# A change to a kernel

A Trainium2 kernel in Tile. Each change is traced through the code before it is run; then its result is given, and at the end why.

## The inputs

From the reference program:

~~~python
D_MODEL = 1024
BATCH = 1
SEQ = 1024
DEPTH = 1
MEM_LEN = 256
M_HEADS = 4
M_DQK = 128
M_DV = 256
CHUNK = 128
CONV_K = 4
D_HEADS = 8
D_HD = 64
D_DV = 2 * D_HD
Q_BLOCK = 128
C_HEADS = 4
C_DQK = 128
C_DV = 256
D_FF = 4 * D_MODEL
N_BRANCH = 3
EPS = 1e-6
M_QK_W = M_HEADS * M_DQK
M_V_W = M_HEADS * M_DV
D_Q_W = D_HEADS * 2 * D_HD
D_V_W = D_HEADS * D_DV
C_Q_W = C_HEADS * C_DQK
C_V_W = C_HEADS * C_DV
IN_SPLIT_SIZES = (M_QK_W, M_QK_W, M_V_W, M_HEADS, M_HEADS, M_V_W, D_Q_W, D_Q_W, D_V_W, C_Q_W)
IN_COLS = sum(IN_SPLIT_SIZES)
kernel_name = 'hybrid_mlstm_diffattn_memxattn_block'
_drawn_inputs = setup_inputs
def setup_inputs(seed: int = 0) -> dict:
    key = jax.random.key(seed)
    ks = iter(jax.random.split(key, 40))
    def nrm(shape, scale):
        return scale * jax.random.normal(next(ks), shape, jnp.float32)
    def gain(shape):
        return 1.0 + nrm(shape, 0.02)
    L = DEPTH
    return {
        'x': nrm((BATCH, SEQ, D_MODEL), 1.0),
        'mem': nrm((BATCH, MEM_LEN, D_MODEL), 1.0),
        'norm_mix_g': gain((L, D_MODEL)),
        'w_in': nrm((L, D_MODEL, IN_COLS), D_MODEL ** -0.5),
        'b_igate': nrm((L, M_HEADS), 0.1),
        'b_fgate': jnp.linspace(3.0, 6.0, M_HEADS, dtype=jnp.float32)[None, :] + nrm((L, M_HEADS), 0.1),
        'conv_w': nrm((L, CONV_K, 2 * M_QK_W), CONV_K ** -0.5),
        'conv_b': nrm((L, 2 * M_QK_W), 0.02),
        'm_norm_g': gain((L, M_V_W)),
        'dq_norm_g': gain((L, D_HD)),
        'dk_norm_g': gain((L, D_HD)),
        'lam_q1': nrm((L, D_HD), 0.1),
        'lam_k1': nrm((L, D_HD), 0.1),
        'lam_q2': nrm((L, D_HD), 0.1),
        'lam_k2': nrm((L, D_HD), 0.1),
        'subln_g': gain((L, D_DV)),
        'cq_norm_g': gain((L, C_DQK)),
        'ck_norm_g': gain((L, C_DQK)),
        'mem_norm_g': gain((L, D_MODEL)),
        'w_mem_kv': nrm((L, D_MODEL, C_Q_W + C_V_W), D_MODEL ** -0.5),
        'w_gate': nrm((L, D_MODEL, N_BRANCH * D_MODEL), D_MODEL ** -0.5),
        'b_gate': nrm((L, N_BRANCH * D_MODEL), 0.02),
        'w_proj_m': nrm((L, M_V_W, D_MODEL), M_V_W ** -0.5),
        'w_proj_d': nrm((L, D_V_W, D_MODEL), D_V_W ** -0.5),
        'w_proj_c': nrm((L, C_V_W, D_MODEL), C_V_W ** -0.5),
        'w_out': nrm((L, D_MODEL, D_MODEL), D_MODEL ** -0.5),
        'norm_mlp_g': gain((L, D_MODEL)),
        'w_up': nrm((L, D_MODEL, D_FF), D_MODEL ** -0.5),
        'w_down': nrm((L, D_FF, D_MODEL), D_FF ** -0.5),
    }
def setup_inputs(seed=0):
    import zlib
    import numpy as np
    out = dict(_drawn_inputs(seed))
    spreads = {}
    factors = {'norm_mix_g': 2.979,
     'b_igate': 64.0,
     'conv_b': 61.391,
     'm_norm_g': 46.861,
     'dq_norm_g': 6.212,
     'dk_norm_g': 6.11,
     'lam_k2': 3.673,
     'subln_g': 34.201,
     'cq_norm_g': 8.0,
     'ck_norm_g': 8.0,
     'mem_norm_g': 8.0,
     'b_gate': 8.0,
     'norm_mlp_g': 8.98}
    for name, (base, spread) in spreads.items():
        noise = np.random.default_rng([zlib.crc32(name.encode()), seed]).standard_normal(out[name].shape)
        drawn = base * np.exp(spread * noise) if base else spread * noise
        out[name] = __import__('jax').numpy.asarray(drawn.astype(out[name].dtype))
    for name, factor in factors.items():
        out[name] = (out[name] * factor).astype(out[name].dtype)
    return out
~~~

## The kernel

This version passes the check below. Parts that the changes do not touch are left out, as marked.

~~~python
import math
from contextlib import ExitStack, contextmanager
import numpy as np
import concourse.bass as bass
import concourse.tile as tile
from concourse import mybir
from concourse.masks import make_identity
F32 = mybir.dt.float32
F32R = mybir.dt.float32r
AF = mybir.ActivationFunctionType
ALU = mybir.AluOpType
AX = mybir.AxisListType
PSUM = bass.MemoryType.PSUM
P = 128
D = 1024
S = 1024
NT = 8
NK = 8
EPS = 1e-6
NEG = -1.0e30
# ... lines 21 to 27 stand in the diff
    def __init__(self, enter, name):
        self.pools = [enter(name=f"{name}{i}", bufs=1, space=PSUM) for i in range(8)]
    def tile(self, shape, dt, tag, name):
        return self.pools[int(tag[-1])].tile(shape, dt, tag=tag, name=name)
def line(pool, shape, dt, tag, name):
    if len(shape) > 2 or shape[1] % 32 == 0:
        return pool.tile(shape, dt, tag=tag, name=name)
    return pool.tile([shape[0], -(-shape[1] // 32) * 32], dt, tag=tag, name=name)[:, 0 : shape[1]]
class Ring:
    def __init__(self, pools):
        self.pools, self.i = pools, -1
    def tile(self, *a, **k):
        self.i += 1
        return self.pools[self.i % len(self.pools)].tile(*a, **k)
class InOrder:
    def __init__(self, tc, eng):
        self.tc, self.eng = tc, eng
    def __getattr__(self, n):
        f = getattr(self.eng, n)
        def g(*a, **k):
            return self.tc.keep_in_program_order(f(*a, **k))
        return g
class Layer:
    def __init__(self, tc, a, out):
        self.tc, self.nc, self.a, self.out = tc, tc.nc, a, out
        self.V, self.A, self.S = tc.nc.vector, tc.nc.scalar, tc.nc.sync
        self.gw, self.graw, self.gate_n, self.gdone = [], {}, 0, 0
        self.n = 0
    def name(self, s):
        self.n += 1
        return f"{s}_{self.n}"
    pinned, defer = False, None
    nmm, kmm = 0, 2
    def pin(self, ins):
        if self.pinned:
            self.tc.keep_in_program_order(ins)
    def mm(self, out, l, r, start, stop):
        self.pin(self.nc.tensor.matmul(out, l, r, start=start, stop=stop))
    def transpose(self, out, x):
        self.pin(self.nc.tensor.transpose(out, x, self.ident))
    def other_tile(self):
        return self.pmm.tile([P, 512], F32, tag=f"mm{1 - self.nmm}", name=self.name("pr"))
    def po_tile(self):
        return self.ptp.tile([P, 512], F32, tag="tp", name=self.name("po"))
    def split2(self, hi, lo, src):
        self.A.copy(hi, src)
        low = lambda: self.V.tensor_sub(lo, src, f32(hi))
        if self.defer is None:
            low()
        else:
            self.defer.append(low)
    def split(self, hi, lo, src, scale=None):
        nc = self.nc
        if scale is None:
            nc.scalar.copy(hi, src)
            nc.vector.tensor_sub(lo, src, f32(hi))
        else:
            nc.scalar.activation(hi, src, AF.Copy, scale=scale)
            nc.vector.scalar_tensor_tensor(out=lo, in0=src, scalar=scale, in1=f32(hi), op0=ALU.mult, op1=ALU.subtract)
    def mm3(self, out, l, r, first, last):
        mm = self.mm
        mm(out, l[0], r[0], start=first, stop=False)
        mm(out, l[0], r[1], start=False, stop=False)
        mm(out, l[1], r[0], start=False, stop=last)
    @contextmanager
    def rings(self, *spec):
        with ExitStack() as c:
            yield [
                Ring([c.enter_context(self.tc.tile_pool(name=f"{n}{i}", bufs=1)) for i in range(k)]) for n, k in spec
            ]
    def rsqrt_mean(self, r, ss, width, n):
        g = self.nc.gpsimd
        g.tensor_scalar(r, ss, 1.0 / width, EPS, op0=ALU.mult, op1=ALU.add)
        g.tensor_tensor(out=r, in0=r, in1=self.mhalf[:, 0:n], op=ALU.pow)
    def load_w(self, src, n, kper):
        nc = self.nc
        nk = src.shape[1]
        out = []
        for k0 in range(0, nk, kper):
            raw = self.rp.tile([P, kper * n], F32, tag="raw", name=self.name("raw"))
# ... lines 108 to 117 left out
        return self.ptp.tile([P, 512], F32, tag="tp", name=self.name("tp"))
# ... lines 119 to 143 left out
    def consts(self, tmp):
# ... lines 145 to 149 left out
        raw = tmp.tile([P, P], F32, name="vraw")
# ... lines 151 to 160 left out
        self.dv = cp.tile([P, 40], F32, name="dv")
        d = self.dv
# ... lines 163 to 181 left out
            r = self.rp.tile([P, kper * n], F32, tag="raw", name=self.name("raw"))
# ... lines 183 to 202 left out
    def phase_x(self, kv, tmp):
# ... lines 204 to 351 left out
        d = self.dv
# ... lines 353 to 367 left out
    def branch_c(self, pool, room):
# ... lines 369 to 374 left out
        def stream():
# ... lines 376 to 391 left out
            for _ in range(32):
                next(self.gates)
# ... lines 394 to 411 left out
            V.scalar_tensor_tensor(out=mx[:, 4:8], in0=mx[:, 0:4], scalar=-1.0, in1=r4, op0=ALU.mult, op1=ALU.mult)
            pr[t] = [sc, mx]
        def exps(t):
            sc, mx = pr[t]
            r4 = Q[t][1]
            pe = pool.tile([P, D], F32, tag="cpe", name=self.name("cpe"))
            for h in range(4):
                s = slice(h * 256, (h + 1) * 256)
                A.activation(
                    pe[:, s], sc[:, s], AF.Exp, bias=mx[:, 4 + h : 5 + h], scale=r4[:, h : h + 1],
                    accum_out=mx[:, 8 + h : 9 + h],
                )
            pr[t] = [pe, mx]
        def probs(t):
            pe, mx = pr[t]
            V.reciprocal(mx[:, 8:12], mx[:, 8:12])
            p4 = pe.rearrange("p (h m) -> p h m", h=4)
            e = V if t == NT - 1 else nc.gpsimd
            e.tensor_mul(p4, p4, mx[:, 8:12].unsqueeze(2).broadcast_to([P, 4, 256]))
        def ptr(hf, h, j):
            pt = self.tp_tile()
            for i in range(4):
                c = h * 256 + j * P
                self.transpose(pt[:, i * P : (i + 1) * P], pr[hf * 4 + i][0][:, c : c + P])
            t = pool.tile([P, 2, 512], F32R, tag="cpT", name=self.name("cpT"))
            self.split2(t[:, 0], t[:, 1], pt)
            pT[hf, h, j] = t
        def values(hf, h):
            sc = self.sc_tile()
            for v in range(2):
                c = h * 256 + v * P
                for j in range(2):
                    self.mm3(
                        sc[:, v * 512 : v * 512 + 512], (self.mv[:, j, 0, c : c + P], self.mv[:, j, 1, c : c + P]),
                        (pT[hf, h, j][:, 0], pT[hf, h, j][:, 1]), j == 0, j == 1,
                    )
            for v in range(2):
                y = pool.tile([P, 512], F32, tag="y", name=self.name("yc"))
                if v == 0 and hf:
                    A.copy(y, sc[:, 0:512])
                else:
                    V.tensor_copy(y, sc[:, v * 512 : v * 512 + 512])
                self.store_y(2, h * 2 + v, hf, y)
        items = []
        add = lambda p, f, *x: items.append((p, lambda: f(*x)))
        for t in range(NT):
            b = 8 * t + 17 - 2 * (t == 7)
            add(b, scores, t)
            add(8 * t + 12, turn, t)
            add(b + 4 - (t == 7), exps, t)
            add(b + 9 - (t == 7), probs, t)
        for k in range(NK):
            add(41 + 2 * k + k // 2, self.gate_load)
        self.wqk, self.wv = {}, {}
        def begin():
            room()
            self.early = self.pieces(self.wv, 3, self.a["wmv3"], 264, 4)
        add(72, begin)
        for p in (78, 80, 82, 84, 86, 88, 90, 92):
            add(p, lambda: next(self.early))
        b4 = ((58, 64), (66, 69), (70, 74), (75, 79)), ((84, 87), (87, 90), (90, 93), (93, 96))
        for hf in range(2):
            for h in range(4):
                b, c = b4[hf][h]
                add(b, ptr, hf, h, 0)
                add(b + 1, ptr, hf, h, 1)
                add(c, values, hf, h)
        self.weave(stream(), items)
        self.pinned = False
        self.S, self.V, self.A = nc.sync, nc.vector, nc.scalar
    def gate_fetch(self, n):
        if n < NG * NK and n not in self.graw:
            g, k = divmod(n, NK)
            r = self.grp.tile([P, 512], F32, tag="raw", name=self.name("raw"))
            self.S.dma_start(r.rearrange("p (k n) -> p k n", k=2), self.a["wgate"][g][:, k : k + 2, :])
            self.graw[n], self.graw[n + 1] = r[:, 0:256], r[:, 256:512]
    def gate_load(self):
        n = self.gate_n
        if n == NG * NK:
# ... lines 491 to 497 stand in the diff
        self.gw.append((t[:, 0], t[:, 1]))
        self.gate_n = n + 1
    def gate_steps(self, runs):
        nc = self.nc
        g = 0
        for run in runs:
            for r in range(run):
                while self.gate_n < (g + 1) * NK:
                    self.gate_load()
                w = self.gw[g * NK : g * NK + NK]
                for q in range(4):
                    m, hf = divmod(q, 2)
                    ft = g * 2 + m
                    s = slice(hf * 512, (hf + 1) * 512)
                    c = slice(m * P, (m + 1) * P)
                    ps = self.mm_tile()
                    for k in range(NK):
                        self.mm3(ps, (w[k][0][:, c], w[k][1][:, c]), (self.hT[:, k, 0, s], self.hT[:, k, 1, s]), k == 0, k == NK - 1)
                        at = (3, 7, 11, 15, 19, 23, 26, 30)
                        if r < run - 1 and q * NK + k in at and self.gate_n < (g + 2) * NK:
                            self.gate_load()
                        self.gdone = (g * 4 + q) * NK + k + 1
                        if k < NK - 1:
                            yield
                    t = self.gpool.tile([P, 512], F32, tag="gt", name=self.name("gt"))
                    self.A.activation(t, ps, AF.Tanh, bias=self.bg[:, ft : ft + 1], scale=0.5)
                    (self.A if g == NG - 2 else nc.sync).dma_start(self.gdr[ft, :, s], t)
                    yield
                g += 1
    def weave(self, stream, items):
        items = sorted(items, key=lambda i: i[0])
        pos = 0
        for _ in stream:
            pos += 1
            while items and items[0][0] <= pos:
                items.pop(0)[1]()
        for _, f in items:
            f()
    def m_gates(self, pool, gi, gf, ps):
        nc = self.nc
        V = nc.vector
        W = 32
        def tl(n):
            return pool.tile([W, P], F32, name=n)
        self.transpose(ps[0:W, 0:P], gi)
        self.transpose(ps[0:W, P : 2 * P], gf)
        i_, f_ = ps[0:W, 0:P], ps[0:W, P : 2 * P]
        e, u, w, s, b, aa, ca = (tl(n) for n in ("g_e", "g_u", "g_w", "g_s", "g_b", "g_a", "g_c"))
        g, z = ca, e
        nc.scalar.activation(e, f_, AF.Abs)
        nc.scalar.activation(e, e, AF.Exp, scale=-1.0)
        V.tensor_scalar_add(u, e, 2.0)
        V.reciprocal(u, u)
        V.tensor_mul(u, u, e)
        V.tensor_mul(w, u, u)
        V.tensor_scalar(s, w, 1.0 / 15, 1.0 / 13, op0=ALU.mult, op1=ALU.add)
        yield
        for c in (11, 9, 7, 5, 3, 1):
            V.tensor_mul(s, s, w)
            V.tensor_scalar_add(s, s, 1.0 / c)
        V.scalar_tensor_tensor(out=s, in0=s, scalar=2.0, in1=u, op0=ALU.mult, op1=ALU.mult)
        V.scalar_tensor_tensor(out=s, in0=f_, scalar=0.0, in1=s, op0=ALU.min, op1=ALU.subtract)
        V.memset(z, 0.0)
        yield
        V.tensor_tensor_scan(b, s, z, 0.0, op0=ALU.add, op1=ALU.add)
        V.tensor_sub(aa, i_, b)
        V.tensor_tensor_scan(ca, aa, aa, NEG, op0=ALU.max, op1=ALU.max)
        two = pool.tile([W, 2], F32, name="g_two")
        V.tensor_copy(two[:, 0:1], ca[:, P - 1 : P])
        V.tensor_copy(two[:, 1:2], b[:, P - 1 : P])
        dr = nc.dram_tensor("g_dr", (W, 2), F32).ap()
        nc.sync.dma_start(dr, two)
        am = pool.tile([4, 8, 2], F32, name="g_am")
        nc.sync.dma_start(am, dr.rearrange("(t h) c -> h t c", h=4))
        yield
        am2 = pool.tile([4, 2, 8], F32, name="g_am2")
        V.tensor_copy(am2[:, 0], am[:, :, 0])
        V.tensor_copy(am2[:, 1], am[:, :, 1])
        m = pool.tile([4, 9], F32, name="g_m")
# ... lines 577 to 625 left out
    def m_first(self, gp, sxp, wop, evp, pbk):
# ... lines 627 to 642 left out
        units = [(self.gdr, 2 * g, a["wgq"][g - NG]) for g in range(NG, 12)]
# ... lines 644 to 684 left out
        gt = sxp[3].tile([P, 8, 2, 256], F32R, tag="sx", name=self.name("gws"))
        class GW:
            i = -1
            def tile(_, *x, **k):
                _.i += 1
                return gt[:, _.i]
# ... lines 691 to 730 left out
        for _ in range(32):
            next(self.gates)
# ... lines 733 to 798 left out
    def branch_m(self, pool, tail):
# ... lines 800 to 812 left out
                raw = self.rp.tile([P, 512], F32, tag="raw", name=self.name("raw"))
# ... lines 814 to 996 left out
        filler = self.gates
# ... lines 998 to 1054 left out
        raw = {}
        def load(hd, k):
            r = self.rp.tile([P, 768], F32, tag="raw", name=self.name("raw"))
# ... lines 1058 to 1073 left out
    def d_gemm(self, pool, kv):
        nc = self.nc
        V, A = self.V, self.A
        self.after, self.prep = [], []
        kls = [pool.tile([P, 2, 512], F32R, tag=f"dkl{i}", name=f"dkl{i}") for i in range(4)]
# ... lines 1079 to 1081 left out
        def turns(rw, rr, vh, j, rest):
            qT = pool.tile([P, 2, 512], F32R, tag="dq", name=self.name("dq"))
            kd = pool.tile([P, 2, 512], F32R, tag="dk", name=self.name("dk"))
# ... lines 1085 to 1115 left out
        def evict(ps, i, rw, vh, rr, j):
            v = pool.tile([P, 2, P], F32R, tag="dv", name=self.name("dv"))
            self.split2(v[:, 0], v[:, 1], ps[:, 256:384])
            A.copy(rw[:, i], ps[:, 0:256].rearrange("p (a d) -> p a d", a=4))
            scr = pool.tile([P, 256], F32, tag="dscr", name=self.name("dscr"))
# ... lines 1121 to 1131 left out
        for j in range(16):
            hd, hf = divmod(j, 2)
            w = self.dw[hd]
            rr = pool.tile([P, 64], F32, tag="drr", name=self.name("drr"))[:, 0:16].rearrange("p (a b) -> p a b", a=4)
            rw = pool.tile([P, 4, 4, 64], F32, tag="draw", name=self.name("draw"))
# ... lines 1137 to 1146 left out
    def branch_d(self, pool, dw):
# ... lines 1148 to 1152 left out
        gates = self.gates
        NS = 64
        def fill(n):
            for _ in range(n):
                if next(gemm, None) is None and self.gdone < (NG - 1) * 32:
                    next(gates)
# ... lines 1159 to 1172 left out
        def scores(s, c):
# ... lines 1174 to 1177 left out
            if c == 0:
                info[s] = [
                    [pool.tile([P, D], F32, tag=f"dpe{q}", name=self.name("dpe")) for q in range(2)],
                    pool.tile([P, 64], F32, tag="dst", name=self.name("dst"))[:, 0:8],
# ... lines 1182 to 1214 left out
        def turn(s, h2):
            hf, i = divmod(s % 8, 4)
            nb = 4 if h2 < hf else i + 1
            pt = self.tp_tile()
            for j in range(nb):
                c0 = (h2 * 4 + j) * P
                self.transpose(pt[:, j * P : (j + 1) * P], info[s][0][0][:, c0 : c0 + P])
            aT = pool.tile([P, 2, 512], F32R, tag="daT", name=self.name("daT"))
            info[s].append(aT)
            n = nb * P
            return (
                lambda: A.copy(aT[:, 0, 0:n], pt[:, 0:n]),
                lambda: V.tensor_sub(aT[:, 1, 0:n], pt[:, 0:n], f32(aT[:, 0, 0:n])),
            )
        def values(s):
            hd, i8 = divmod(s, 8)
            hf, i = divmod(i8, 4)
            t8 = info[s][1]
            po = self.po_tile()
            first = True
            for h2 in range(hf + 1):
                nb = 4 if h2 < hf else i + 1
                aT = info[s][2 + h2]
                v = kv[hd * 2 + h2][3]
                for j in range(nb):
                    s_ = slice(j * P, (j + 1) * P)
                    last = h2 == hf and j == nb - 1
                    self.mm(po[:, 0:256], aT[:, 0, s_], v[j].rearrange("p a d -> p (a d)"), start=first, stop=False)
                    self.mm(po[:, 0:128], aT[:, 1, s_], v[j][:, 0], start=False, stop=last)
                    first = False
            if i == 0:
                oS[s // 4] = pool.tile([P, 4, P], F32, tag="doS", name=self.name("doS"))
            o = oS[s // 4]
            A.activation(o[:, i], po[:, 0:128], AF.Copy, scale=t8[:, 6:7])
            V.scalar_tensor_tensor(
                out=o[:, i], in0=po[:, 128:256], scalar=t8[:, 6:7], in1=o[:, i], op0=ALU.mult, op1=ALU.add
            )
        def norm(hh, part):
            o = oS[hh]
            if part == 0:
                scr = pool.tile([P, 512], F32, tag="dscr2", name=self.name("dscr2"))
                A.activation(scr, o.rearrange("p a d -> p (a d)"), AF.Square)
                sums[hh] = scr
            if part == 1:
                so = pool.tile([P, 4], F32, tag="dso", name=self.name("dso"))
                V.tensor_reduce(so, sums[hh].rearrange("p (a d) -> p a d", a=4), axis=AX.X, op=ALU.add)
                self.rsqrt_mean(so, so, 128, 4)
                sums[hh] = so
            if part == 2:
                V.tensor_mul(o, o, sums[hh].unsqueeze(2).broadcast_to([P, 4, P]))
            if part == 3:
                pt = self.tp_tile()
                for i in range(4):
                    self.transpose(pt[:, i * P : (i + 1) * P], o[:, i])
                y = pool.tile([P, 512], F32, tag="y", name=self.name("yd"))
                A.activation(y, pt, AF.Copy, scale=self.gsub)
                self.store_y(1, hh // 2, hh % 2, y, A if hh == 15 else nc.sync)
        self.after, self.prep = [], []
        for n in range(8):
            p = self.prep.pop(0) if self.prep else None
            fill(1)
            if p:
                p[0]()
            fill(2)
            if p:
                p[1]()
            after()
            fill(3)
            ahead(n)
            if p:
                p[2]()
            fill(2)
        for s in range(NS + 5):
            hh, i = divmod(s - 2, 4)
            more = s < NS
            if more:
                scores(s, 0)()
            p = self.prep.pop(0) if self.prep else None
            if 1 <= s <= NS:
                combine(s - 1)
            if p:
# ... lines 1296 to 1308 stand in the diff
                exp = scores(s, 1)
            self.defer = []
            if 1 <= s <= NS:
                hi, lo = turn(s - 1, 0)
                hi()
                ahead(s)
                if more:
                    exp()
                if s % 8 != 6:
                    fill(1)
                lo()
                lows()
                if (s - 1) % 8 >= 4:
                    hi, lo = turn(s - 1, 1)
                    hi()
                    lo()
            else:
                ahead(s)
                if more:
                    exp()
                fill(1)
                lows()
            if p:
                p[2]()
            if hh >= 1 and i < 2 and s <= NS:
                norm(hh - 1, 1 + i)
            fill(1)
            if 2 <= s < NS + 2 and i == 3:
                norm(hh, 0)
        assert self.gdone == (NG - 1) * 32 and len(kv) == 16
        self.pinned = False
        self.V, self.A = nc.vector, nc.scalar
    PROD = ((0, 0), (1, 2), (4, 4), (5, 5), (2, 6), (3, 3), (6, 1))
    PASSES = (
        (0, (0, 1)), (1, (0, 1)), (2, (0, 1, 2)), (3, (0, 1, 2, 3)),
        (0, (2, 3, 4)), (1, (2, 3, 4, 5)), (2, (3, 4, 5, 6)), (3, (4, 5, 6, 7)),
        (0, (5, 6, 7, 8)), (1, (6, 7, 8, 9)), (2, (7, 8, 9, 10)), (3, (8, 9, 10, 11)),
        (0, (9, 10, 11, 12)), (1, (10, 11, 12, 13)), (2, (11, 12, 13, 14)),
        (0, (13, 14, 15)), (1, (14, 15)), (2, (15,)), (3, (12, 13, 14, 15)),
    )
    def mlp(self, sp, ssq, E):
        tc, nc, a = self.tc, self.nc, self.a
        V0, S0, A0, G0 = nc.vector, nc.sync, nc.scalar, nc.gpsimd
        V, S, A, G = (InOrder(tc, e) for e in (V0, S0, A0, G0))
        half = lambda d, f, hf: d[f, :, hf * 512 : (hf + 1) * 512]
        one_ = lambda n: E(name=n, bufs=1)
        gl0, gl1, xo2, xo3, ev, wop1, xo0, xo1, xtp, xrp, wr0, wr1, wr2, acc0, wop2, wop3, wr3, one, top = (
            one_(n)
            for n in (
                "gl0", "gl1", "xo2", "xo3", "ev", "wop1", "xo0", "xo1", "xtp", "xrp", "wr0", "wr1", "wr2", "acc0",
                "wop2", "wop3", "wr3", "tone", "top",
            )
        )
        gl = gl0, gl1
        rb = one.tile([P, D], F32, tag="rb2", name="rb2")
        slots = (xo0, xo1, xo2, xo3)
        wrp, wop = Ring([wr0, wr1, wr2, wr3]), Ring([wop1, wop2, wop3])
        self.pinned = True
        mv = self.mm
        ups = [(0, (0, 1)), (1, (0, 1, 2, 3)), (0, (2, 3))] + [(u, (0, 1, 2, 3)) for u in range(2, 16)]
        srcs = [a["wup"][u][:, kp] for u, kps in ups for kp in kps]
        nup = len(srcs)
        srcs += [a["wdown"][g][:, q] for g, qs in self.PASSES for q in qs]
        raws, W = [], []
        def raw(S=S):
            n = len(raws)
            if n < len(srcs):
                r = wrp.tile([P, 8, P], F32, tag="wraw", name=self.name("wraw"))
                S.dma_start(r[:, 0:4], srcs[n])
                raws.append(r)
        def wsum(n, G=G):
            if n < len(srcs):
                r = raws[n]
                G.tensor_add(r[:, 4], r[:, 0], r[:, 3])
                G.tensor_sub(r[:, 5], r[:, 4], r[:, 1])
                G.tensor_sub(r[:, 6], r[:, 1], r[:, 0])
                G.tensor_sub(r[:, 7], r[:, 2], r[:, 5])
        def wsp(A=A, V=V):
            m = len(W)
# ... lines 1388 to 1707 left out
    def projections(self, wr, ws, xr, a0, a1):
# ... lines 1709 to 1799 left out
        for n, _ in enumerate(self.gates, 1):
# ... lines 1801 to 1806 left out
        x2.slot = a3
# ... lines 1808 to 1813 left out
        gt = {}
        def gate(b, u, i):
# ... lines 1816 to 1818 left out
            gt[b, u, i] = t
        def gates(b, u):
# ... lines 1821 to 1840 left out
        def merge_c(u, e):
            for i in (1, 3, 2, 0):
                STT(mg[4 * u + i], gt.pop((2, u, i)), e[:, i])
        def merge_d(u, e):
            for i in (1, 3, 2, 0):
                t = gt[1, u, i]
# ... lines 1847 to 1851 left out
        def parts(u):
            for i in (1, 3, 2, 0):
                f = 4 * u + i
                mg[f] = mgp.tile([P, 512], F32R, tag="ml", name=self.name("ml"))
                split(hi[f], mg[f], gt.pop((1, u, i)))
        def unit(b, n, merge):
# ... lines 1858 to 1869 left out
            more = lambda: gates(b, u + 1) if u < 3 else None
# ... lines 1871 to 1884 left out
        gates(2, 0)
# ... lines 1886 to 1906 left out
        slots = [(hf, g, m) for hf in range(2) for g in range(4) for m in range(2)]
# ... lines 1908 to 1914 left out
        def merge_m(n, ps):
            hf, g, m = slots[n]
            i = 2 * m + hf
            t = gt.pop((0, g, i))
# ... lines 1919 to 1965 left out
        gates(1, 0)
# ... lines 1967 to 2000 left out
    def tail(self, rows, one, co, ci):
# ... lines 2002 to 2016 left out
        gts = [one(c1, f"gt{i}") for i in range(4)]
# ... lines 2018 to 2028 left out
            w0, hi, mg = rows.send({f: mhp.tile([P, 512], F32R, name=f"mh{f}") for f in range(8, 16)})
            wr, ws = self.out_pools
            self.rp = Tag(wr, "wraw")
            self.wp = Tag([ws[2], ev, ws[0], ws[1]], "w")
            op = Tag(op, "op")
            for g in range(4):
                def res(m, hf, ps):
                    f = g * 2 + m
                    s = slice(hf * 512, (hf + 1) * 512)
                    x = fetch(a["xT"], f, hf)
                    V.scalar_tensor_tensor(out=x, in0=ps, scalar=0.5, in1=x, op0=ALU.mult, op1=ALU.add)
                    nc.sync.dma_start(half(self.x1d, f, hf), x)
                    if f == 0:
                        nc.scalar.activation(ssq[:, s], x, AF.Square)
                    else:
                        q = op.tile([P, 512], F32, tag="sq", name=self.name("sq"))
                        nc.scalar.activation(q, x, AF.Square)
                        G.tensor_add(ssq[:, s], ssq[:, s], q)
                    h = op.tile([P, 512], F32, tag="h2", name=self.name("h2"))
                    nc.scalar.activation(h, x, AF.Copy, scale=self.vec[:, R_MLP + f : R_MLP + f + 1])
                    nc.sync.dma_start(half(self.h2d, f, hf), h)
                w = w0 if g == 0 else self.load_w(a["wout"][g], 256, 4)
                self.group(w, lambda k, i, hf: mg[2 * k + hf] if i else hi[2 * k + hf], res, g == 0)
        c1.close()
        co.close()
        self.pw = Banks(lambda *x, **k: c9.enter_context(tc.tile_pool(*x, **k)), "pw")
        self.mlp(sp, ssq, lambda *x, **k: c9.enter_context(tc.tile_pool(*x, **k)))
        c9.close()
        c0.close()
    def run(self):
        tc, nc = self.tc, self.nc
        with ExitStack() as ctx:
            E = lambda *x, **k: ctx.enter_context(tc.tile_pool(*x, **k))
            self.cp = E(name="consts", bufs=1)
            E(name="edge", bufs=1, side="right").tile([P, 24], F32, name="edge")
            with tc.tile_pool(name="ctmp", bufs=1) as ctmp, tc.tile_pool(name="ptc", bufs=1, space=PSUM) as self.ptp:
                self.consts(ctmp)
            c = self.cp
            self.one0 = c.tile([P, 2], F32, name="one0")
            self.zero2 = c.tile([P, 2], F32, name="zero2")
            nc.vector.memset(self.one0[:, 0:1], 1.0)
            nc.vector.memset(self.one0[:, 1:2], 0.0)
            nc.vector.memset(self.zero2, 0.0)
            self.tmaskT = c.tile([P, P], F32, name="tmaskT")
            nc.gpsimd.memset(self.tmaskT, 0.0)
            nc.gpsimd.affine_select(
                out=self.tmaskT, in_=self.tmaskT, pattern=[[1, P]], compare_op=ALU.is_ge, fill=NEG, base=0,
                channel_multiplier=-1,
            )
            dt = lambda n, s: nc.dram_tensor(n, s, F32).ap()
            self.yd = [dt("y0", (8, P, D))] + [dt(f"y{b}", (4, P, 7, 512)) for b in (1, 2)]
            self.gdr = dt("gates", (24, P, D))
            self.thd = dt("tho_d", (8, P, D))
            self.x1d = dt("x1_d", (8, P, D))
            self.h2d = dt("h2_d", (8, P, D))
            self.rd = dt("r_d", (16, P, 7, 512))
            with ExitStack() as c1:
                E1 = lambda *x, **k: c1.enter_context(tc.tile_pool(*x, **k))
                self.pmm = E1(name="pmm", bufs=1, space=PSUM)
                self.ptp = E1(name="ptp", bufs=2, space=PSUM)
                sct = ExitStack()
                self.psc = sct.enter_context(tc.tile_pool(name="psc", bufs=2, space=PSUM))
                hp = E1(name="hp", bufs=1)
                self.hT = hp.tile([P, NK, 2, S], F32R, name="hT")
                with ExitStack() as c2:
                    E2 = lambda *x, **k: c2.enter_context(tc.tile_pool(*x, **k))
                    kv = E2(name="kv", bufs=1)
                    cr = ExitStack()
                    self.wp = cr.enter_context(tc.tile_pool(name="wp", bufs=4, side="right"))
                    self.rp = cr.enter_context(tc.tile_pool(name="rp", bufs=5, side="right"))
                    cw, cq = ExitStack(), ExitStack()
                    def room():
                        cr.close()
                        R = lambda c, n, k: Ring([c.enter_context(tc.tile_pool(name=f"{n}{i}", bufs=1, side="right")) for i in range(k)])
                        self.wp = R(cw, "wpa", 8)
                        self.wrp = R(cq, "wrm", 4)
                    with tc.tile_pool(name="ptmp", bufs=1) as tmp0, tc.tile_pool(name="ptmp2", bufs=2) as tmp, tc.tile_pool(name="ptmp8", bufs=8) as tmp8:
                        class T:
                            def tile(_, shape, dt, tag, name):
# ... lines 2108 to 2114 stand in the diff
                                p = {"cpe": pc4, "cpT": pc3, "cscr": pc1, "gt": pc1, "cqT": pc1}.get(tag, pc)
                                return line(p, shape, dt, tag, name)
                        self.gpool = T2()
                        self.branch_c(T2(), room)
                with ExitStack() as c3:
                    E3 = lambda *x, **k: c3.enter_context(tc.tile_pool(*x, **k))
                    R3 = lambda n, k, **kk: Ring([E3(name=f"{n}{i}", bufs=1, **kk) for i in range(k)])
                    c3.push(cw)
                    gm = E3(name="gm", bufs=1)
                    with ExitStack() as c4:
                        E4 = lambda *x, **k: c4.enter_context(tc.tile_pool(*x, **k))
                        R4 = lambda n, k, **kk: Ring([E4(name=f"{n}{i}", bufs=1, **kk) for i in range(k)])
                        c4.push(cq)
                        sxp = [E4(name=f"sxp{i}", bufs=1) for i in range(4)]
                        wop, evp = R4("wom", 3), R4("evm", 2)
                        sct.close()
                        pbk = E4(name="pbk", bufs=1, space=PSUM)
                        self.m_first(gm, sxp, wop, evp, pbk)
                    self.psc = E1(name="psc2", bufs=2, space=PSUM)
                    self.rp = R3("rpm", 6, side="right")
                    self.wp.pools += R3("wpb", 20).pools[::-1]
                    self.wp.i = 7
                    pm1, pm, pm3, pm2 = (E3(name=n, bufs=b) for n, b in (("pm1", 1), ("pm", 2), ("pm3", 3), ("pm2", 2)))
                    class T3:
                        def tile(_, shape, dt, tag, name):
                            p = pm3 if tag == "pre" else pm2 if tag == "tho" else pm if tag in ("gt", "ngb", "wib", "cv", "Ch", "C", "hss", "den") else pm1
                            return line(p, shape, dt, tag, name)
                    self.gpool, self.gwp, self.grp = T3(), self.wp, self.rp
                    self.branch_m(T3(), 1)
                cw, cr = ExitStack(), ExitStack()
                self.wp, self.rp, ptm = (
                    Ring([c.enter_context(tc.tile_pool(name=f"{n}{i}", bufs=1)) for i in range(k)])
                    for c, n, k in ((cw, "wpg", 14), (cr, "rpg", 2), (cr, "ptm", 1))
                )
                if True:
                    dw = self.d_weights()
                    with tc.tile_pool(name="pg", bufs=2) as self.gpool, tc.tile_pool(name="pys", bufs=2) as pys, ExitStack() as c5:
                        self.gwp = Ring([c5.enter_context(tc.tile_pool(name=f"wpq{i}", bufs=1, side="right")) for i in range(8)])
                        self.grp = Ring([c5.enter_context(tc.tile_pool(name=f"rpq{i}", bufs=1, side="right")) for i in range(2)])
                        for n in range(32):
                            next(self.gates)
                            if n in (3, 7, 11, 15, 19, 23, 26, 30):
                                next(dw)
                            if n in (0, 8):
                                t = pys.tile([P, 8, 512], F32, tag="pys", name=f"pys{n}")
                                nc.sync.dma_start(t[:, 0:4], self.yd[2][2 + n // 8][:, 0:4])
                                self.block_sums(nc.vector, t[:, 0:3], t[:, 3:7])
                                nc.sync.dma_start(self.yd[2][2 + n // 8][:, 3:7], t[:, 3:7])
                    self.gwp, self.grp = self.wp, self.rp
                    with tc.tile_pool(name="pd", bufs=2) as pd, tc.tile_pool(name="pd3", bufs=3) as pd3, tc.tile_pool(name="pdm", bufs=1) as pdm, tc.tile_pool(name="pd5", bufs=2) as pd5, tc.tile_pool(name="pdv", bufs=5) as pdv, tc.tile_pool(name="pdv2", bufs=17) as pdv2, tc.tile_pool(name="pd4", bufs=4) as pd4:
                        self.tmask = ptm.tile([P, D], F32, name="tmask")
                        nc.gpsimd.memset(self.tmask, 0.0)
                        nc.gpsimd.affine_select(
                            out=self.tmask[:, D - P : D], in_=self.tmask[:, D - P : D], pattern=[[-1, P]],
                            compare_op=ALU.is_ge, fill=NEG, base=0, channel_multiplier=1,
# ... lines 2170 to 2177 stand in the diff
                    cr.close()
                    co, ci, cl = ExitStack(), ExitStack(), ExitStack()
                    one = lambda c, n, **k: c.enter_context(tc.tile_pool(name=n, bufs=1, reuse_waits="tile", **k))
                    wr = [one(co, f"pwr{i}", side="right") for i in range(3)]
                    ws = [one(co, f"pws{i}", side="right") for i in (2, 1, 0)]
                    xr = one(co, "pxr", side="right")
                    a0, a1 = ([one(ci, f"pa{i}{j}", side="right") for j in range(2)] for i in range(2))
                    ws = ws[::-1]
                    self.out_pools = wr, ws
                    rows = self.projections(wr, ws, xr, a0, a1)
                    with tc.tile_pool(name="pgh", bufs=2, side="right", reuse_waits="tile") as self.gpool:
                        next(rows)
                    cw.close()
            self.tail(rows, one, co, ci)
_IN_SHAPES = {}
def pack(i):
    w_in = i["w_in"][0]
    def grp(w, cols):
        return np.ascontiguousarray(w[:, cols].reshape(-1, P, len(cols)).transpose(1, 0, 2))
    r = lambda a, n: list(range(a, a + n))
    w = {}
    w["x"] = i["x"][0]
    w["xT"] = i["x"][0].T.reshape(8, P, S)
    w["mem"] = i["mem"][0]
    kv = i["w_mem_kv"][0]
    w["wkv"] = np.stack([grp(kv, r(g * 512, 512)) for g in range(3)])
    w["wcq"] = grp(w_in, r(6152, 512))
    w["wmv3"] = grp(w_in, r(1792, 264))
    w["wmv"] = np.stack([grp(w_in, r(1024 + 256 * h, 256)) for h in range(3)])
    w["wmqk"] = np.stack([grp(w_in, r(128 * h, 128) + r(512 + 128 * h, 128)) for h in range(4)])
    w["wd"] = np.stack([grp(w_in, r(3080 + 128 * h, 128) + r(4104 + 128 * h, 128) + r(5128 + 128 * h, 128)) for h in range(8)])
    def quads(m):
        k, n = m.shape
        q = m.reshape(k // 256, 2, P, n // 256, 2, P)
        q = np.stack([q[:, 0, :, :, 1], q[:, 0, :, :, 0], q[:, 1, :, :, 0], q[:, 1, :, :, 1]], 0)
        return q.transpose(3, 2, 1, 0, 4)
    wg = i["w_gate"][0]
    w["wgate"] = np.stack([grp(wg, r(256 * g, 256)) for g in range(NG)])
    w["wgq"] = quads(wg[:, 256 * NG :])
    w["wmo"] = quads(w_in[:, 2056:3080])
    for n, s in (("wpm", "w_proj_m"), ("wout", "w_out")):
        w[n] = np.stack([grp(i[s][0], r(256 * g, 256)) for g in range(4)])
    w["wpd"], w["wpc"] = quads(i["w_proj_d"][0]), quads(i["w_proj_c"][0])
    w["wup"] = quads(i["w_up"][0])
    w["wdown"] = quads(i["w_down"][0])
    w["vecs"] = np.concatenate(
        [
            i["norm_mix_g"][0].reshape(8, P), i["mem_norm_g"][0].reshape(8, P), i["norm_mlp_g"][0].reshape(8, P),
            i["m_norm_g"][0].reshape(8, P), i["conv_b"][0].reshape(8, P), i["conv_w"][0].reshape(32, P),
            i["b_gate"][0].reshape(24, P), i["subln_g"], i["cq_norm_g"], i["ck_norm_g"],
            np.concatenate([i["dq_norm_g"], i["dq_norm_g"]], 1), np.concatenate([i["dk_norm_g"], i["dk_norm_g"]], 1),
        ]
    )
    w["lamv"] = np.concatenate([i["lam_q1"][0], i["lam_k1"][0], i["lam_q2"][0], i["lam_k2"][0]])
    w["gbias"] = np.concatenate([i["b_igate"][0], i["b_fgate"][0]])
    return w
def kernel(**inputs):
    import concourse.bacc as bacc
    from concourse.bass_utils import run_bass_kernel_spmd
    w = pack({k: np.asarray(v) for k, v in inputs.items()})
    nc = bacc.Bacc("TRN2", target_bir_lowering=False, num_devices=1, dynamic_dma_scratch_size=1024)
    arrays, args = {}, {}
    for k, v in w.items():
        v = np.ascontiguousarray(v)
        arrays[f"in_{k}"] = v
        args[k] = nc.dram_tensor(f"in_{k}", v.shape, mybir.dt.from_np(v.dtype), kind="ExternalInput").ap()
    out = nc.dram_tensor("out_0", (NK, P, S), F32, kind="ExternalOutput").ap()
    with tile.TileContext(nc) as tc:
        Layer(tc, args, out).run()
    r = run_bass_kernel_spmd(nc, [arrays], core_ids=[0])
    return np.ascontiguousarray(r.results[0]["out_0"].reshape(D, S).T).reshape(1, S, D)
~~~

## The check

Each version is built for the chip and then run in the instruction-level simulator with its race detector on. The run must end, and the outputs must be finite and agree with the reference within bounds. A version can fail by a data race, a semaphore race, a deadlock, NaN or inf, wrong values, a read of memory that it has not written, or a refusal by the build. The simulator fills memory that was never written with NaN and refuses most reads of bytes that still belong to an earlier tile. Tile gives a tile its slot at its first write; tiles of one tag take their slots in the order in which the code first writes them, while other ready work may be reordered; a deadlock over slots is found when the kernel is built. The race detector takes semaphore waits and drains, with what follows from them, as order. Queue order serves between TensorE's matmuls and transposes, except in the row-tile case below; on another engine it does not order a compute instruction's write after an earlier compute instruction's read, whatever the distance. It also counts as data races, when nothing orders them, two engines on one PSUM bank and 32-partition quadrant, reads included; two matmuls from different row tiles of one tiling mode into one bank and quadrant; and two Pool instructions in which different Q7 cores both read or both write the same 16 partitions, the cores being counted from each operand's start partition. A wait on an engine's compute instruction covers its earlier compute instructions. Most reads of SBUF or PSUM bytes last written under another tensor's name are refused, padding included.

## Change 1, to the kernel above

~~~diff
--- before.py
+++ after.py
@@ -21,7 +21,7 @@
 LAM_INIT = 0.8 - 0.6 * math.exp(-0.3 * 0)
 R_MIX, R_MEM, R_MLP, R_MN, R_CB, R_CW, R_BG = 0, 8, 16, 24, 32, 40, 72
 R_SUB, R_CQ, R_CK, R_DQ, R_DK, R_END = 96, 97, 98, 99, 100, 101
-NG = 9
+NG = 8
 def f32(ap):
     return ap.bitcast(F32)
 class Banks:
@@ -491,7 +491,7 @@
             return
         if n % 2 == 0:
             self.gate_fetch(n)
-            if (n + 2) % NK or (n + 2) // NK not in (1, 2, 3, 4, 5, 8):
+            if (n + 2) % NK or (n + 2) // NK not in (1, 2, 3, 4, 5):
                 self.gate_fetch(n + 2)
         t = self.gwp.tile([P, 2, 256], F32R, tag="w", name=self.name("w"))
         self.split2(t[:, 0], t[:, 1], self.graw.pop(n))
@@ -1296,13 +1296,13 @@
                 p[0]()
             if hh >= 1 and i < 2 and s > NS:
                 norm(hh - 1, 1 + i)
-            fill(4 if s > 1 else 3)
+            fill(2 if s >= NS - 8 else 4 if s > 1 else 3)
             if 2 <= s < NS + 2:
                 values(s - 2)
             if p:
                 p[1]()
             after()
-            fill(3 if s < 2 or s % 8 == 6 else 2)
+            fill(1 if s >= NS - 8 else 3 if s < 2 or s % 8 == 6 else 2)
             if hh >= 1 and i == 2:
                 norm(hh - 1, 3)
             if more:
@@ -2108,7 +2108,7 @@
                                 p = tmp8 if tag in ("xk", "r1") else tmp if tag in ("mx", "sq", "r4", "kr", "rm") else tmp0
                                 return line(p, shape, dt, tag, name)
                         self.phase_x(kv, T())
-                    self.gates = self.gate_steps((1, 1, 1, 1, 1, 4))
+                    self.gates = self.gate_steps((1, 1, 1, 1, 1, 3))
                     with tc.tile_pool(name="rpc", bufs=2) as self.grp, tc.tile_pool(name="pc", bufs=2) as pc, tc.tile_pool(name="pc1", bufs=1) as pc1, tc.tile_pool(name="pc3", bufs=3) as pc3, tc.tile_pool(name="pc4", bufs=8) as pc4, tc.tile_pool(name="wpc", bufs=8) as self.gwp:
                         class T2:
                             def tile(_, shape, dt, tag, name):
@@ -2170,8 +2170,7 @@
                         )
                         class T4:
                             def tile(_, shape, dt, tag, name):
-                                tag = "dscr2" if tag == "gt" else tag
-                                p = pd5 if tag == "draw" else pdv if tag == "drr" else pdv2 if tag == "dv" else pd4 if tag == "dk" else pdm if tag.startswith("dkl") else pdm if tag == "dpe1" else pd3 if tag in ("daT", "dst") else pdm if tag in ("dscr", "dscr2") else pd
+                                p = pd5 if tag == "draw" else pdv if tag == "drr" else pdv2 if tag == "dv" else pd4 if tag == "dk" else pdm if tag.startswith("dkl") else pdm if tag == "dpe1" else pd3 if tag in ("daT", "dst") else pdm if tag in ("dscr", "dscr2", "gt") else pd
                                 return line(p, shape, dt, tag, name)
                         self.gpool = T4()
                         self.branch_d(T4(), dw)
~~~

### Trace

1. Hunks in order.
   - `NG = 9` becomes 8. This touches the `gate_fetch`/`gate_load` bounds, `units` in `m_first`, `g == NG - 2`, the `(NG - 1) * 32` limits, and the packing of `wgate` and `wgq`.
   - `gate_load`: 8 leaves the list of group boundaries without prefetch. It touches the `raw` tiles of `self.grp`.
   - `branch_d`: two `fill` counts shrink for `s >= NS - 8`.
   - `gate_steps((1, 1, 1, 1, 1, 4))` becomes `(..., 3)`.
   - `T4`: tag `gt` no longer becomes `dscr2`. It gets its own tag in `pdm`, bufs 1, 2 KiB per partition.

2. Do the runs match NG? 1+1+1+1+1+3 = 8 groups. `w = self.gw[g * NK : g * NK + NK]` reaches at most g = 7, entries 56 to 63, and `gate_load` returns at `n == NG * NK` = 64. Each group yields 4·(7+1) = 32 times, so there are 256 steps in all. The counts agree.

3. Where is each group spent? `branch_c` and `m_first` each run `range(32)`, taking groups 0 and 1. `branch_m` takes `filler`, whose lines are left out. The `pg` block takes 32, and `branch_d` stops at `gdone` = 224, the end of group 6. The undisturbed first five runs of 1 fit group 4 in `pg`, because its `wpq` pools close with no prefetch alive. `branch_d` then gets groups 5 and 6 (old: 5, 6, 7), and `projections` drains group 7 (old: 8). The early groups are unaltered.

4. Does the assertion `self.gdone == (NG - 1) * 32` still hold with less filling? Each old trip fills 8: s = 0 gives 3+3+1+1, a middle trip such as s = 20 gives 4+2+1+1, and s = 22 (22 % 8 = 6) gives 4+3+0+1. The prologue gives 8·(1+2+3+2) = 64. By the end of s = 55 that is 64 + 56·8 = 512 calls.
   The new tail covers s = 56 to 68, 13 trips: 2+1+1+1 = 5 each, except s = 62 with 2+1+0+1 = 4. That is 12·5+4 = 64 calls, for a total of 576; the old total was 512+104 = 616.
   `d_gemm` has 16 values of j. Four row blocks of eight k steps would give 32 yields each, 512 in all. The yield lines are left out, so 512 is inferred.
   With 512, the call that finds `gemm` empty already does `next(gates)`, so 64 gate steps fit exactly. After the n-th step `gdone` has grown by n, since the eighth step of each q includes the eviction before its yield. So 160+64 = 224. There is no slack, but the equality is met. The old slack was 616-512-96 = 8, consistent with a tuned count.

5. Are D's deferred pieces emitted? `prep` pops one per trip. With the gemm finished by about s = 56, the list is fed at the same times as before, because no fill before s = 56 altered. Gate steps at s >= 56 add nothing to `prep`. They can add to `defer` through `split2`, and `lows()` remains once in each trip. The body of `lows` stands in left-out lines. The last gate loads come in group 6, step 30, the 63rd call, which falls at the end of the tail. The last trip, s = 68, has 5 calls: numbers 60 to 64. Call 63 is its fourth, the `fill(1)` directly before `lows()` in the `else` arm. Is it step 30 or 31?

6. Step index 30 is reached when `q * NK + k` = 30, in the 31st step of the group, which is overall call 32+31 = 63. In s = 68 the calls are 60, 61 (first fill), 62 (second), 63 (`fill(1)` before `lows`), 64 (last). The load's `low` would be appended before `lows()`, provided `self.defer = []` was set earlier in the trip; it is set after the second fill. So the lo half of tile 63 is emitted.
   What of a load during the first fills, before `self.defer = []` resets the list? Step 26 is overall call 59, the last `fill(1)` of s = 67, after `lows()`. Its `low` sits in `defer` if that list still stands, and the next trip's reset would drop it unless something runs it in between. The printed line between them is `after()` or a left-out reset, and `lows` may also set `defer` to None.
   The old schedule had loads in first fills too: its calls 1 to 6 of a trip precede the reset, and step 3, overall call 4, lies there. The old version placed loads there and would have lost lo halves if the reset dropped them, so that list must be emptied or None at that point. Positions in the trip where old loads fell include the first fill (call 4), the last fill (call 8) and others, so the last fill is covered too: old step 7 is call 8. The body of `lows` itself is unseen.

7. Do weight slots collide? `self.gwp = self.wp` is a ring of 14 with bufs 1. Group 5 takes 8 slots, group 6 the next 6 plus group 5's slots k = 0 and 1, at steps 26 and 30. Their last reads are steps 24 and 25, already emitted. Group 7 takes group 5's slots k = 2 to 7, then group 6's k = 0 and 1, again at 26 and 30. No load waits on a later matmul. The pools outlive `next(rows)`, since `cw.close()` follows it.

8. Does the removed 8 alter raw tiles? Index 64 now fails `n < NG * NK`, so the entry was dead. Raw 56 is fetched in `gate_load(54)` into ring position of raw 52, whose splits 52 and 53 are already emitted. It is popped in group 6, before `cr.close()`. All graw entries up to 63 are used inside `branch_d`.

9. Gate output: `g == NG - 2` is now group 6, still the last group of `branch_d`; group 7 leaves on `nc.sync`. The new `gt` tile is [128, 512] F32, written fully by the Tanh activation before its DMA. The next `gt` comes eight steps later and waits only for that earlier DMA. `dscr2` stays for `norm`. No cycle appears.

10. Space, in KiB: hT 64, `wpg` 14·3 = 42, `rpg` 6, `ptm` 4, `pd` (dq 8, dpe0 8, y 4, doS 4, dso 0.25), draw 8, drr 1.25, dv 17, dk 16, dkl 16, dpe1 4, dscr 1, dscr2 2, gt 2, daT 12, dst 0.75: 220.25, or 225536 bytes. Constants printed are small (masks of 512 bytes and a few vectors), about 2 KiB. The `wpg` size of 3 KiB is inferred, constants are partly left out, and the kernel asks for `dynamic_dma_scratch_size=1024`. The Trainium skill gives 224 KiB active per partition, so about 223 would remain against roughly 222.3. It is tight, not shown to overflow.

11. `m_first` now has `range(8, 12)`, four units, and `wgq` holds 12-8 = 4 groups of columns from 2048, so `wgq[g - NG]` stays in range and ft 16 to 23 are written. Together with groups 0 to 7 (ft 0 to 15) all 24 rows are covered. The left-out loop bodies may hold counts tied to three units; nothing printed does. In `projections` the drain of `self.gates` stands before `gates(2, 0)` and `gates(1, 0)`, so group 7 (ft 14, 15) is emitted before its reads.

12. Weighing: no certain fault is found. The chief risks are the exactly zero slack in the fill count, the 2 KiB in `pdm`, and unseen counts in `m_first`. The riskiest new access is the `gt` write in `branch_d`, closed by its single DMA reader per tile. The forecast is that the version will pass; if not, a build refusal (space or the assertion) would be first.

Verdict before the run: it passes the check (chance of passing: 77 in 100).

### Result

The version passed the check.

## Why change 1 passed

A near version deadlocked:

~~~text
DeadlockException: Deadlock detected!
Tile raw_1963_12703 (needed by I-12704, InstDMACopy from kernel.py::486) is waiting for a slot of tag 'raw' of pool 'rpg0' (bufs=1); all of that tag's slots are held by raw_1917_12443.
Tile gt_1931_12514 (needed by I-12515, InstActivation from kernel.py::48) is waiting for a slot of tag 'dscr2' of pool 'pdm' (bufs=1); all of that tag's slots are held by dscr2_1925_12489.
Tile raw_1971_12764 (needed by I-12765, InstDMACopy from kernel.py::486) is waiting for a slot of tag 'raw' of pool 'rpg1' (bufs=1); all of that tag's slots are held by raw_1945_12584.
[cut]
~~~

From that version to this one:

~~~diff
--- before.py
+++ after.py
@@ -2171,6 +2171,5 @@
                         class T4:
                             def tile(_, shape, dt, tag, name):
-                                tag = "dscr2" if tag == "gt" else tag
-                                p = pd5 if tag == "draw" else pdv if tag == "drr" else pdv2 if tag == "dv" else pd4 if tag == "dk" else pdm if tag.startswith("dkl") else pdm if tag == "dpe1" else pd3 if tag in ("daT", "dst") else pdm if tag in ("dscr", "dscr2") else pd
+                                p = pd5 if tag == "draw" else pdv if tag == "drr" else pdv2 if tag == "dv" else pd4 if tag == "dk" else pdm if tag.startswith("dkl") else pdm if tag == "dpe1" else pd3 if tag in ("daT", "dst") else pdm if tag in ("dscr", "dscr2", "gt") else pd
                                 return line(p, shape, dt, tag, name)
                         self.gpool = T4()
~~~

The place most likely to break is the eviction in `gate_steps`, `t = self.gpool.tile([P, 512], F32, tag="gt"`, during the tail of `branch_d`. `norm(hh, 0)` writes a `dscr2` tile at the end of a trip. `tensor_reduce` in `norm(hh - 1, 1 + i)` reads it in the next trip, after that trip's earlier fills as long as `s <= NS`.

With eight calls per trip, every eighth gate call was the last `fill(1)`, after that read and before the next `norm(hh, 0)`. With five calls (four at s = 62), the gate calls of s = 62 are 31 to 34. Call 32 evicts there before `norm(14, 1)`, while the tile written at the end of s = 61 is live.

In the near version `tag = "dscr2" if tag == "gt" else tag` put both in one slot of `pdm`, and the message says it: `gt_1931_12514` waits for `dscr2`, held by `dscr2_1925_12489`. The activation needs a slot that only the later reduce frees. Likely the pinned Scalar work behind it blocks what the reduce follows, and the `raw` waits on `rpg0` and `rpg1` are consequences. That the pair is that of s = 62 is recounted from the code, with the 512 gemm yields that step 4 infers; it is not printed.

Here `gt` has its own slot in `pdm`. The rule is the code's one buffer per tag with first writes in code order; the message confirms it.

On a chip. No chip run of this version is shown, and a pass in the simulator leaves that open.

The trace in hindsight. Step 9 decided it: `gt` has its own tile and its next write "waits only for that earlier DMA", which is true. It never placed the evictions against `norm`, so it did not see why the tag had to be separated: at s = 62 the eviction falls between the two `norm` parts. Recounted: 64 fill calls in the tail, 225536 bytes, and ring slots 2 to 9 for group 7 all hold. Step 4 (512 gemm yields), step 6 (`lows`), step 10 (constants) and step 11 (unit loops) rested on left-out lines. The pass settles that the count meets the assertion, that the pools fit and that no low half is lost.

To carry over. When a change alters how many filler steps run per trip, recount where each filler's tile is first written against the live span of any one-slot tag it shares, trip by trip, before trusting the sharing.
